# A change to a kernel

A Trainium2 kernel in raw Bass. Each change is traced through the code before it is run; then its result is given, and at the end why.

## The inputs

From the reference program:

~~~python
D_MODEL = 1024
BATCH = 1
SEQ = 256
DEPTH = 2
GRID_W = 64
CTX_LEN = 256
N_MIXERS = 2
GLA_HEADS = 4
GLA_DK = D_MODEL // 2
GLA_DV = D_MODEL
GLA_DK_HEAD = GLA_DK // GLA_HEADS
GLA_DV_HEAD = GLA_DV // GLA_HEADS
GLA_LOW_RANK = 16
GLA_GATE_NORM = 16.0
GLA_CHUNK = 64
ROPE_BASE = 10000.0
NA_HEADS = 16
NA_HEAD_DIM = D_MODEL // NA_HEADS
NA_KH = 8
NA_KW = 16
D_FF = 2816
CONV_W = 3
EPS = 1e-6
DEPTH_2 = 1
N_META = 16
D_MIX = D_MODEL
D_HYENA = D_MIX // 2
D_HGRN = D_MIX - D_HYENA
HYENA_ORDER = 2
SHORT_CONV = 3
FILTER_EMB = 33
FILTER_BANDS = (FILTER_EMB - 1) // 2
FILTER_HIDDEN = 64
DECAY_TARGET = 1e-2
FAST_DECAY_PCT = 0.3
SLOW_DECAY_PCT = 1.5
HGRN_HEAD_DIM = 128
HGRN_HEADS = D_HGRN // HGRN_HEAD_DIM
CHUNK = 64
N_GROUPS = 8
EXPERTS_PER_GROUP = 8
N_EXPERTS = N_GROUPS * EXPERTS_PER_GROUP
TOP_K = 2
D_EXPERT = D_MODEL // 2
MOE_BLOCK = 128
D_HYENA_PROJ = (HYENA_ORDER + 1) * D_HYENA
D_HGRN_PROJ = 5 * D_HGRN
D_IN_PROJ = D_HYENA_PROJ + D_HGRN_PROJ
def setup_inputs(seed=0):
    out = dict(first_inputs(seed))
    for name, value in second_inputs(seed + 1).items():
        if name != "x":
            out[name + "_2"] = value
    return out
def setup_inputs(seed=0):
    import zlib
    import numpy as np
    out = dict(_drawn_inputs(seed))
    spreads = {}
    factors = {'norm1_g': 3.395,
     'norm2_g': 3.411,
     'ffn_conv_b': 3.646,
     'gla_a_b': 3.18,
     'gla_norm_g': 5.121,
     'na_rpb': 7.567,
     'conv_b_2': 2.674,
     'filt_freq_2': 6.135,
     'hyena_norm_2': 5.34,
     'lb_fwd_2': 8.0,
     'lb_bwd_2': 8.0,
     'hgrn_norm_2': 6.954,
     'norm_mix_2': 3.166,
     'norm_ffn_2': 4.088,
     'norm_final_2': 5.642}
    for name, (base, spread) in spreads.items():
        noise = np.random.default_rng([zlib.crc32(name.encode()), seed]).standard_normal(out[name].shape)
        drawn = base * np.exp(spread * noise) if base else spread * noise
        out[name] = __import__('jax').numpy.asarray(drawn.astype(out[name].dtype))
    for name, factor in factors.items():
        out[name] = (out[name] * factor).astype(out[name].dtype)
    return out
~~~

## The kernel

This version passes the check below. Parts that the changes do not touch are left out, as marked.

~~~python
from contextlib import ExitStack
import numpy as np
import concourse.bass as bass
from concourse import mybir
F32 = mybir.dt.float32
F32R = mybir.dt.float32r
I32 = mybir.dt.int32
U32 = mybir.dt.uint32
ALU = mybir.AluOpType
ACT = mybir.ActivationFunctionType
AX_X = mybir.AxisListType.X
P = 128
# ... lines 13 to 16 left out
D_FF = 2816
FC = D_FF // P
# ... lines 19 to 31 left out
W_GLA, W_FFN, W_NA = 8, FC + DC, 12
# ... lines 33 to 47 left out
COLS = [("c2", 2 * DC), ("n1", 2 * DC), ("n2", 2 * DC), ("fin", DC), ("ada_b", 2 * 48),
        ("fcw", 2 * 3 * FC), ("fcb", 2 * FC), ("gab", 2 * HEADS), ("gng", 2),
# ... lines 50 to 56 left out
KA_N = 6 * 128
# ... lines 58 to 62 left out
def first_block_slabs(d):
# ... lines 64 to 70 left out
    def ffn(l):
        for j in range(FC // 2):
# ... lines 73 to 78 left out
        for m in range(DC):
            out.append(([(0, P, cols(d["ffn_w_out"][l], P * m, P))], FC, P, ("ffn_out_mm", 8 * l + m + 1)))
# ... lines 81 to 94 left out
def build(nc, d, out):
    ctx = ExitStack()
    with ctx:
# ... lines 98 to 107 left out
        S = Sems()
        pb = [ctx.enter_context(nc.psum_tensor(f"bank{i}", [P, 512], F32)) for i in range(8)]
# ... lines 110 to 116 left out
        ka = sb("ka", [P, KA_N])
# ... lines 118 to 142 left out
        ident = ka[:, 0:128]
        m_half = [ka[:, 128:256], ka[:, 384:512]]
        m_cross = [ka[:, 256:384], ka[:, 512:640]]
        striu = ka[:, 640:768]
# ... lines 147 to 160 left out
        g_h_lo, g_w_hi = tr(DC, TT), [tr(DC, 256) for _ in range(2)]
# ... lines 162 to 166 left out
        f_act, f_t1 = t(FC, TT), t(4, TT)
        f_at = t.at[0]
        t = carve(tensor=arena_r)
        f_lo = t(FC, TT)
        t.at[0] = f_at
        h_hi = t(DC, TT)
        f_hi_rest = carve(f_at - 4 * TT, tensor=arena_r)(FC - DC, TT)
        W_HALF, W_OUT = DC * 256, FC * P
        w_at = AW - 3 * W_HALF
        assert f_at + DC * TT <= w_at and f_at - 4 * TT + (FC - DC) * TT <= w_at - 320
# ... lines 177 to 254 left out
        for name, k in (("ada", ADA_N), ("gla", 6), ("gla_out", 2), ("ffn0", FC // 2 + ADA_N), ("ffn0_out", DC), ("na", 6), ("na_out", 2),
# ... lines 256 to 265 left out
        def ada_slab(g):
            s = g % ADA_N
            return FIRST["ada"] + s if g < ADA_N else FIRST["ffn0"] + min(2 * s + 1, FC // 2 + ADA_N - 1)
# ... lines 269 to 322 left out
        def _(sp):
# ... lines 324 to 326 left out
                if n == out2_slab:
                    sp.wait_ge(S["spec_mm"], 12)
                for o, wd, view in parts:
                    sp.dma_start(place[n][:, :, o:o + wd], view).then_inc(S[landed[n][0]], 16)
            weights = (d["w_gate_2"], d["w_up_2"], d["w_down_2"])
            def load(n):
                if n < NSLOT:
                    sp.wait_ge(S[first_free[n][0]], first_free[n][1])
                elif (n - NSLOT) % 3 < 2:
                    sp.wait_ge(S["gu_mm"], (n - NSLOT) // 3 + 1)
                else:
                    sp.wait_ge(S["down_mm"], (n - NSLOT) // 3 + 1)
                sp.dma_start(e_slot[n % NSLOT], weights[n % 3][n // 3, :, :]).then_inc(S[e_in[n % NSLOT][0]], 16)
            for n in range(3 * GE * MIDDLE):
                load(n)
            sp.wait_ge(S["tables"], 1)
            table = r_tab.bitcast(I32)
            n_extra = sp.value_load(table[0:1, EXTRA:EXTRA + 1], min_val=0, max_val=EXTRA)
            with sp.Fori(0, EXTRA) as j:
                with sp.If(j < n_extra):
                    e = sp.value_load(table[0:1, bass.ds(j, 1)], min_val=0, max_val=NE - 1)
                    sp.wait_ge(S["gu_mm"], GE * MIDDLE)
                    sp.wait_ge(S["down_mm"], GE * MIDDLE)
                    sp.wait_ge(S["x_done"], j + 1)
                    for part in range(3):
                        v = weights[part][bass.ds(e, 1), :, :].rearrange("o p n -> p (o n)")
                        sp.dma_start(e_slot[part], v).then_inc(S["x_in"], 16)
            sp.wait_ge(S["x_done"], n_extra + 1)
            for n in range(3 * GE * MIDDLE, 3 * NE):
                load(n)
            sp.wait_ge(S["out_set"], 1)
            sp.dma_start(out[0:P, :], r_h2[:, 0, :]).then_inc(S["stored"], 16)
            sp.wait_ge(S["stored"], 32)
        @block.gpsimd
        def _(pool):
            pool.dma_start(xT[:, :, :], d["xT"].rearrange("(c p) t -> p c t", p=P)).then_inc(S["xT_in"], 16)
            for i, n in enumerate((1024, 256, 128, 512)):
                pool.memset(ones[:, i, :], 1.0 / n).then_inc(S["ones_set"], 1)
            pool.memset(one1[:, :], 1.0).then_inc(S["ones_set"], 1)
            pool.memset(ada_sc, 0.0).then_inc(S["sc_zero"], 1)
            pool.memset(eps[:, :], EPS).then_inc(S["ones_set"], 1)
            pool.wait_ge(S["gate_y"], 8)
            pool.memset(ada_sc, 0.0).then_inc(S["sc_zero"], 1)
            pool.wait_ge(S["na_v_mm"], 16)
            pool.memset(n_bias[:, :, :], 0.0).then_inc(S["zeroed"], 1)
            pool.wait_ge(S["zeroed"], 1)
            for i in range(2 * NA_H):
                if i >= 4:
                    pool.wait_ge(S["na_add"], i - 3)
                pool.dma_start(n_bias[:, i % 4, 0:NT], d["na_bias"][i // 2, i % 2]).then_inc(S[f"na_bias_in{i % 4}"], 16)
            pool.wait_ge(S["ffn_out_mm"], 2 * DC)
            pool.dma_start(zT[:, :, 0:N_META], d["metaT"].rearrange("(c p) t -> p c t", p=P)).then_inc(S["meta_in"], 16)
            pool.dma_start(f_z[0:EMB, :], d["k_zT"]).then_inc(S["b2_in"], 16)
            pool.dma_start(f_w12[0:EMB, 0, :], d["filt_w1_2"]).then_inc(S["b2_in"], 16)
            pool.dma_start(f_w12[0:HID, 1, :], d["filt_w2_2"]).then_inc(S["b2_in"], 16)
            pool.wait_ge(S["ffn_out_x"], 3 * DC)
            pool.dma_start(q_scan, d["k_scan2"][:, 0:2 * T2]).then_inc(S["b2_in"], 16)
            pool.dma_start(q_mask, d["k_scan2"][:, 2 * T2:2 * T2 + 2 * P].rearrange("p (a n) -> p a n", n=P)).then_inc(S["b2_in"], 16)
            pool.wait_ge(S["fin_h"], DC)
            for i, (t0, n) in enumerate(TTILE):
                pool.dma_start(w_dft[0:n, i, :], d["k_dft"][t0:t0 + n, :]).then_inc(S["dft_in"], 16)
            for i in range(6):
                f0, n = FT[i % 3]
                pool.dma_start(w_inv[0:n, i, :], d["k_idft"][(i // 3) * NF + f0:(i // 3) * NF + f0 + n, :]).then_inc(S["dft_in"], 16)
            pool.wait_ge(S["mix_h"], DC)
            pool.wait_ge(S["sq_used"], norms["hyena"][0])
            for i, (t0, n) in enumerate(TTILE):
                pool.dma_start(win[i][0:n, :], d["k_win"][t0:t0 + n, :]).then_inc(S["filt_in"], 16)
            pool.wait_ge(S["hg_v_mm"], 8)
            w3 = d["filt_w3_2"].rearrange("p (r o n) -> r p o n", r=2, n=HY)
            for r in range(2):
                pool.dma_start(fw[HID * r:HID * r + HID, :, :], w3[r]).then_inc(S["filt_in"], 16)
            pool.wait_ge(S["spec_mm"], 12)
            pool.wait_ge(S["o_mm"], A_O + HEADS)
            pool.dma_start(kr, d["k_route"]).then_inc(S["route_in"], 16)
            pool.dma_start(wr, d["w_route"].rearrange("(c p) n -> p c n", p=P)).then_inc(S["route_in"], 16)
            pool.dma_start(gains, d["k_gains"]).then_inc(S["route_in"], 16)
        @block.tensor
        def _(pe):
            mm = pe.matmul
# ... lines 407 to 412 stand in the diff
                mm(pb[bank][:, 0:T], ON[n], sq[:, (q0 + c) % 2, 0:T], start=c == 0, stop=c == chunks - 1).then_inc(S["sq_used"], 1)
            def norm_sum(name, chunks, bank, T, n):
                for c in range(chunks):
                    norm_chunk(name, c, chunks, bank, T, n)
            def residual_norm(name, m, T):
                if m >= 1:
                    norm_chunk(name, m - 1, DC, 7, T, 1024)
                if m == DC - 1:
                    norm_chunk(name, m, DC, 7, T, 1024)
            def split_mm(out, w_hi_, w_lo_, x_hi_, x_lo_, start, stop):
                mm(out, w_hi_, x_hi_, start=start, stop=False)
                mm(out, w_hi_, x_lo_, start=False, stop=False)
                return mm(out, w_lo_, x_hi_, start=False, stop=stop)
            def ffn(l, T, norm):
                for i in range(FC):
                    wl = halves_of(place_r[in_slab(l, i // 2)], i % 2)
                    pe.wait_ge(S["w_lo"], W_GLA + (W_FFN + W_NA) * l + i + 1)
                    for a in range(2):
                        b = (2 * i + a) % 6
                        if i >= 3:
                            pe.wait_ge(S["ffn_act" if a else "ffn_conv"], 22 * l + i - 2)
                        for c in range(DC):
                            if i + a == 0:
                                pe.wait_ge(S["h_lo"], DC * (2 * l + 1) + c + 1)
                            last = split_mm(pb[b][:, 0:T], w_hi[i % 3][:, c, a, :], wl[:, c, a, :], h_hi[:, c, 0:T], hT_r[:, c, 0:T],
                                            c == 0, c == DC - 1)
                        last.then_inc(S["ffn_in_mm"], 1)
                    if l == 0:
                        if i % 2 == 0:
                            ada_rows(ADA_N + i // 2)
                        else:
# ... lines 444 to 449 stand in the diff
                    pe.wait_ge(S["w_lo"], W_GLA + (W_FFN + W_NA) * l + FC + m + 1)
                    if m >= 4:
                        pe.wait_ge(S["ffn_out_x"], 16 * l + halves * (m - 3))
                    for c in range(FC):
                        if m == 0:
                            pe.wait_ge(S["f_lo"], FC * l + c + 1)
                        last = split_mm(pb[m % 4][:, 0:T], wo_hi[m % 2][:, c, :], place_r[FIRST[f"ffn{l}_out"] + m][:, c, :], f_hi(c, T), f_lo[:, c, 0:T],
                                        c == 0, c == FC - 1)
                    last.then_inc(S["ffn_out_mm"], 1)
                    if l == 0 and m == 0:
                        ada_turn(2 * ADA_N - 1)
                    if l == 0 and m == 1:
                        pe.wait_ge(S["ada_mod"], 2 * ADA_N)
                    residual_norm(norm, m, T)
            def project(slab, src, T, ahead, per, norm):
                for m in range(DC):
                    w = got(FIRST[slab] + m // 4)
                    if m >= 4:
                        pe.wait_ge(S["proj_x"], ahead + per * (m - 3))
                    for c in range(DC):
                        last = mm(pb[m % 4][:, 0:T], w[:, c, 128 * (m % 4):128 * (m % 4) + 128], src(c),
                                  start=c == 0, stop=c == DC - 1)
                    last.then_inc(S["proj_mm"], 1)
                    residual_norm(norm, m, T)
            def ada_rows(g):
                w = got(ada_slab(g))
                pe.wait_ge(S["sc_ready"], g // ADA_N + 1)
                if g >= 2:
                    pe.wait_ge(S["ada_row"], g - 1 if g < ADA_N else g)
                for c in range(DC):
                    for j in range(4):
                        last = mm(ada_rows_bank(g)[32 * j:32 * j + 32, 0:P], ada_sc[:, c, :], w[:, c, P * j:P * j + P], start=c == 0, stop=c == DC - 1,
                                  skip_group_check=True)
                last.then_inc(S["ada_mm"], 1)
            def ada_turn(g):
                pe.wait_ge(S["ada_row"], g + 1)
                if g >= 2:
                    pe.wait_ge(S["ada_mod"], g - 1 if g < ADA_N else g)
                pe.transpose(ada_bank(g)[:, 0:P], ada_rows_sb[g // ADA_N][:, g % 2, :], ident).then_inc(S["ada_tr"], 1)
            pe.wait_ge(S["ones_set"], 6)
            norm_sum("n1_0", DC, 7, TT, 1024)
            pe.wait_ge(S["ka_in"], 16)
            for g in range(ADA_N):
                ada_rows(g)
                if g >= 1:
                    ada_turn(g - 1)
            ada_turn(ADA_N - 1)
            def rope_turn(u):
                pe.wait_ge(S["gla_qk_ev"], u + 1)
                if u >= 2:
                    pe.wait_ge(S["rope_s"], u - 1)
                mm(pb[4 + u % 2][:, 0:NT], kg[:, 0:128], g_qk[:, u, 0:NT], start=True, stop=True).then_inc(S["rope_mm"], 1)
            pe.wait_ge(S["gla_in"], 80)
            for u in range(8):
                k = u // 2
                wh, wl, o = g_w_hi[k % 2], half(place_r[FIRST["gla"] + k // 2], k % 2), 128 * (u % 2)
                pe.wait_ge(S["w_lo"], k + 1)
                if u >= 4:
                    pe.wait_ge(S["gla_qk_ev"], u - 3)
                for c in range(DC):
                    if u == 0:
                        pe.wait_ge(S["h_lo"], c + 1)
                    last = split_mm(pb[u % 4][:, :], wh[:, c, o:o + 128], wl[:, c, o:o + 128], g_h_hi[:, c, :], g_h_lo[:, c, :], c == 0, c == DC - 1)
                last.then_inc(S["gla_qk_mm"], 1)
                if u >= 1:
                    rope_turn(u - 1)
            rope_turn(7)
            pe.wait_ge(S["gla_qk_ev"], 8)
            for k in range(4, 8):
                wh, wl = g_w_hi[k % 2], half(place_r[FIRST["gla"] + k // 2], k % 2)
                pe.wait_ge(S["w_lo"], k + 1)
                for u in range(4):
                    if k == 6:
                        pe.wait_ge(S["gla_v_ev"], u + 1)
                    for c in range(DC):
                        last = split_mm(pb[u][:, 256 * (k % 2):256 * (k % 2) + 256], g_h_hi[:, c, 128 * u:128 * u + 128], g_h_lo[:, c, 128 * u:128 * u + 128],
                                        wh[:, c, :], wl[:, c, :], c == 0, c == DC - 1)
                    last.then_inc(S["gla_v_mm"], 1)
            pe.wait_ge(S["rope_s"], 8)
            for dr in range(2):
                for c in range(DC):
                    last = mm(pb[6 + dr][32 * dr:32 * dr + 16, :], g_aw1[:, dr, c, :], hT[:, c, :], start=c == 0, stop=c == DC - 1)
                last.then_inc(S["gla_v_mm"], 1)
            pe.wait_ge(S["gla_v_ev"], 10)
            def gate_logits(hd):
                h, dr = hd // 2, hd % 2
                if hd >= 1:
                    pe.wait_ge(S["gl_min"], hd)
                mm(pb[0][:, :], g_aw2[32 * dr:32 * dr + 16, 128 * h:128 * h + 128], g_low[32 * dr:32 * dr + 16, :], start=True, stop=True)\
                    .then_inc(S["gl_mm"], 1)
            def scan_head(cf, hd):
                h, dr, p = hd // 2, hd % 2, hd % 2
                n = hd
                pe.wait_ge(S["decayed"], 6 * (n + 1))
                if n >= 1:
                    pe.wait_ge(S["att_cp"], n)
                for tt, (t0, m) in enumerate(cf.tiles):
                    last = mm(pb[2][0:m, P * tt:P * tt + m], cf.e2[:, p, t0:t0 + m], cf.tg[:, p, t0:t0 + m], start=True, stop=True)
                if n >= 1:
                    pe.wait_ge(S["kd_cp"], n)
                if hd >= 3 and dr:
                    pe.wait_ge(S["rstd_ready"], norms[cf.norm(h - 1)][1] + 1)
                for i, (t0, m) in enumerate(cf.tiles):
                    last = pe.transpose(pb[3][0:m, 128 * i:128 * i + 128], cf.tm[:, p, t0:t0 + m], ident)
                last.then_inc(S["kd_tr"], 1)
                if h >= 1:
                    pe.wait_ge(S["o_ev"], 2 * h)
                for tt, (t0, m) in enumerate(cf.tiles[:cf.nc_ // 2]):
                    last = mm(pb[7][0:m, P * tt:P * tt + m], cf.dk[:, p, t0:t0 + m], cf.dm[:, p, t0:t0 + m], start=True, stop=True)
                last.then_inc(S["att_mm"], 1)
            def scan_norm(cf, h, hd):
                pe.wait_ge(S["kd_cp"], hd + 1)
                norm_sum(cf.norm(h), cf.DV // 128, 3, cf.T, cf.DV)
            def scan_updates(cf, hd):
                h, dr = hd // 2, hd % 2
                pe.wait_ge(S["kd_cp"], hd + 1)
                for i, c in enumerate(cf.order[dr][:-1]):
                    _, m, tt, p0 = cf.chunks[c]
                    u = u_ahead(cf, hd) + i
                    if u >= 2:
                        pe.wait_ge(S["state"], u - 1)
                    mm(pb[4 + u % 2][:, 0:cf.DV], cf.kdt[p0:p0 + m, tt, :], cf.vv(tt, p0, m, h), start=True, stop=True)\
                        .then_inc(S["u_mm"], 1)
            def scan_out(cf, h):
                pe.wait_ge(S["att_cp"], 2 * h + 2)
                pe.wait_ge(S["state"], u_ahead(cf, 2 * h + 2))
                for e in range(cf.DV // 128):
                    if h >= 1 and e == 0:
                        pe.wait_ge(S["o_ev"], 2 * h)
                    for tt, (t0, tn) in enumerate(cf.tiles):
                        terms = [(t0, tn, cf.v(tt, 0, tn, h, e), cf.att[0:tn, dr, P * tt:P * tt + tn]) for dr in range(2)]
                        for ci, (c0, m, ct, _) in enumerate(cf.chunks):
                            for dr in range(2):
                                if ct == tt and ci != cf.order[dr][0]:
                                    terms.append((c0, m, cf.S[:, dr, ci, 128 * e:128 * e + 128], cf.e3[:, two(h, dr), c0:c0 + m]))
                        for i, (c0, m, l, r) in enumerate(terms):
                            last = mm(pb[6 + e][:, c0:c0 + m], l, r, start=i == 0, stop=i == len(terms) - 1, skip_group_check=True)
                last.then_inc(S["o_mm"], 1)
            gate_logits(0)
            gate_logits(1)
            for hd in range(8):
                scan_head(G, hd)
                if hd + 2 < 8:
                    gate_logits(hd + 2)
                if hd >= 1:
                    pe.wait_ge(S["gla_r_ev"], hd)
                w = got(FIRST["gla"] + 4 + hd // 4)
                for c in range(DC):
                    last = mm(pb[1][:, :], w[:, c, 128 * (hd % 4):128 * (hd % 4) + 128], hT[:, c, :], start=c == 0, stop=c == DC - 1)
                last.then_inc(S["gla_r_mm"], 1)
                if hd >= 2 and hd % 2 == 0:
                    scan_norm(G, hd // 2 - 1, hd)
                scan_updates(G, hd)
                if hd % 2:
                    scan_out(G, hd // 2)
            scan_norm(G, HEADS - 1, 7)
# ... lines 606 to 613 stand in the diff
                for u in range(8):
                    k = 4 * part + u // 2
                    wh, wl, o = w_half[k % 3], half(place_r[FIRST["na"] + k // 2], k % 2), 128 * (u % 2)
                    pe.wait_ge(S["w_lo"], W_GLA + W_FFN + k + 1)
                    if u >= 4:
                        pe.wait_ge(S[name + "_ev"], u - 3)
                    elif part:
                        pe.wait_ge(S["na_q_ev"], u + 5)
                    for c in range(DC):
                        if part + u == 0:
                            pe.wait_ge(S["h_lo"], 2 * DC + c + 1)
                        last = split_mm(pb[u % 4][:, 0:T], wh[:, c, o:o + 128], wl[:, c, o:o + 128], h_hi[:, c, 0:T], hT_r[:, c, 0:T],
                                        c == 0, c == DC - 1)
                    last.then_inc(S[name + "_mm"], 1)
            for k in range(8, 12):
                wh, wl = w_half[k % 3], half(place_r[FIRST["na"] + k // 2], k % 2)
                pe.wait_ge(S["w_lo"], W_GLA + W_FFN + k + 1)
                for u in range(4):
                    if k == 8:
                        pe.wait_ge(S["na_k_ev"], u + 5)
                    elif k == 10:
                        pe.wait_ge(S["na_v_ev"], u + 1)
                    for c in range(DC):
# ... lines 637 to 642 stand in the diff
                p0 = 64 * (h % 2)
                if i >= 3:
                    pe.wait_ge(S["na_add"], i - 2)
                mm(NA_BANK[i % 3][:, :], n_q[p0:p0 + 64, h // 2, 128 * qt:128 * qt + 128], n_k[p0:p0 + 64, h // 2, :], start=True, stop=True)\
                    .then_inc(S["na_s_mm"], 1)
            def na_out(i):
                h = i // 2
                pe.wait_ge(S["na_pt"], i + 1)
                if i >= 2:
                    pe.wait_ge(S["na_o_ev"], i - 1)
                p0 = 64 * (h % 2)
                for k in range(4):
                    last = mm(pb[4 + i % 2][p0:p0 + 64, 0:128], n_v[:, k, 64 * h:64 * h + 64], n_pt[:, i % 2, 128 * k:128 * k + 128], start=k == 0, stop=k == 3)
                last.then_inc(S["na_o_mm"], 1)
            na_scores(0)
            na_scores(1)
            for i in range(2 * NA_H):
                if i + 2 < 2 * NA_H:
                    na_scores(i + 2)
                pe.wait_ge(S["na_p"], i + 1)
                if i >= 2:
                    pe.wait_ge(S["na_pt"], i - 1)
                for k in range(4):
                    last = pe.transpose(pb[2 + i % 2][:, 128 * k:128 * k + 128], n_s[:, i % 3, 128 * k:128 * k + 128], ident)
                last.then_inc(S["na_tr"], 1)
                if i >= 1:
                    na_out(i - 1)
            na_out(2 * NA_H - 1)
# ... lines 671 to 681 stand in the diff
                    k = 2 * slab + u // 2
                    wh, wl, o = w_half[k % 3], half(place_r[FIRST["in2"] + k // 2], k % 2), 128 * (u % 2)
                    pe.wait_ge(S["w_lo"], W_IN2 + k + 1)
                    if u >= 4:
                        pe.wait_ge(S[ev], ahead + u - 3)
                    elif prev:
                        pe.wait_ge(S[prev[0]], prev[1] - 3 + u)
                    for c in range(DC):
                        if slab + u == 0:
                            pe.wait_ge(S["h_lo"], 4 * DC + c + 1)
                        last = split_mm(pb[u % 4][:, 0:T2], wh[:, c, o:o + 128], wl[:, c, o:o + 128], h2_hi[:, c, :], h2_lo[:, c, :],
                                        c == 0, c == DC - 1)
                    last.then_inc(S[name], 1)
            in2(0, 12, "hy_mm", "hy_conv", None)
            pe.wait_ge(S["b2_in"], 80)
            mm(pb[4][0:HID, 0:T2], f_w12[0:EMB, 0, :], f_z[0:EMB, :], start=True, stop=True).then_inc(S["filt_mm"], 1)
            in2(3, 8, "hg_mm", "hg_ev", ("hy_conv", 12))
            in2(5, 4, "hg_mm", "hg_ev", ("hg_ev", 8), 8)
            pe.wait_ge(S["filt_sin"], 1)
            mm(pb[5][0:HID, 0:T2], f_w12[0:HID, 1, :], f_h[0:HID, :], start=True, stop=True).then_inc(S["filt_mm"], 1)
            pe.wait_ge(S["hg_ev"], 12)
            for k in range(12, 16):
                wh, wl = w_half[k % 3], half(place_r[FIRST["in2"] + k // 2], k % 2)
                pe.wait_ge(S["w_lo"], W_IN2 + k + 1)
                for u, (t0, m) in enumerate(H_TILES if k < 14 else H_TILES[:2]):
                    b = (u if k < 14 else 3 * (u + 1))
                    for c in range(DC):
                        last = split_mm(pb[b][0:m, 256 * (k % 2):256 * (k % 2) + 256], h2_hi[:, c, t0:t0 + m], h2_lo[:, c, t0:t0 + m],
                                        wh[:, c, :], wl[:, c, :], c == 0, c == DC - 1)
                    last.then_inc(S["hg_v_mm"], 1)
            def head_scores(h):
                tb, tm, tg, e2, e3, qe3 = q_set[h % 2]
                pe.wait_ge(S["decayed"], A_DECAYED + 5 * (h + 1))
                if h >= 1:
                    pe.wait_ge(S["att_cp"], A_ATT + h)
                late = CH // 2
                for dr in range(2):
                    for tt in range(2):
                        o, t0 = P * (2 * dr + tt), P * tt
                        x = late * (1 - dr)
                        mm(pb[2][:, o:o + P].rearrange("p (c n) -> p c n", n=CH)[:, :, x:x + late], e2[:, dr, t0:t0 + P],
                           tg[:, dr, t0:t0 + P].rearrange("p (c n) -> p c n", n=CH)[:, :, x:x + late], start=True, stop=True)
                        for c in range(2):
                            r0 = CH * c + late * dr
                            last = mm(pb[2][r0:r0 + late, o + r0:o + r0 + late], e2[:, dr, t0 + r0:t0 + r0 + late], tg[:, dr, t0 + r0:t0 + r0 + late],
                                      start=True, stop=True, skip_group_check=True)
                last.then_inc(S["att_mm"], 1)
                if h >= 1:
                    pe.wait_ge(S["kd_cp"], A_KD + h)
                    pe.wait_ge(S["state"], A_STATE + 7 * h)
                for dr in range(2):
                    for tt in range(2):
                        o, t0 = P * (2 * dr + tt), N_META + P * tt
                        pe.transpose(pb[3][:, o:o + P], tm[:, dr, t0:t0 + P], ident)
                pe.transpose(pb[5][0:N_META, 3 * P:4 * P], tm[:, 0, 0:N_META], ident).then_inc(S["kd_tr"], 1)
            def head_updates(h):
                pe.wait_ge(S["kd_cp"], A_KD + h + 1)
                v = q_v[:, :, P * h:P * h + P]
                mm(pb[4][:, 0:P], q_kdt[0:N_META, 4, :], v[0:N_META, 2, :], start=True, stop=True)
                for c, dr in ((0, 0), (1, 0), (2, 0), (3, 1), (2, 1), (1, 1)):
                    p0, (b, i) = CH * (c % 2), H_U[dr][c]
                    u = mm(pb[b][:, P * i:P * i + P], q_kdt[p0:p0 + CH, 2 * dr + c // 2, :], v[p0:p0 + CH, c // 2, :], start=True, stop=True)
                    if dr and c < 3:
                        u.then_inc(S["u_mm"], 1)
            def head_out(h):
                tb, tm, tg, e2, e3, qe3 = q_set[h % 2]
                bank = pb[6 + h % 2]
                pe.wait_ge(S["att_cp"], A_ATT + h + 1)
                pe.wait_ge(S["state"], A_STATE + 7 * (h + 1))
                if h >= 2:
                    pe.wait_ge(S["gate_y"], A_GATE + 2 * (h - 1))
                for tt in range(2):
                    o = P * tt
                    for dr in range(2):
                        mm(bank[:, o:o + P], q_att[:, 2 * dr + tt, :], q_v[:, tt, P * h:P * h + P], start=dr == 0, stop=False, skip_group_check=True)
                    terms = [(c, dr, H_FROM[dr][c]) for dr in range(2) for c in (2 * tt, 2 * tt + 1) if c in H_FROM[dr]]
                    for i, (c, dr, st) in enumerate(terms):
                        r0 = CH * (c % 2)
                        last = mm(bank[r0:r0 + CH, o:o + P], qe3[:, dr, CH * c:CH * c + CH], q_S[:, st, :], start=False, stop=i == len(terms) - 1,
                                  skip_group_check=True)
# ... lines 762 to 812 left out
            for h in range(HEADS):
                pe.wait_ge(S["gate_y"], A_GATE + 2 * HEADS)
                for tt in range(2):
                    o = 256 * (h % 2) + P * tt
                    last = pe.transpose(pb[6 + h // 2][:, o:o + P], q_g[:, tt, P * h:P * h + P], ident)
                last.then_inc(S["kd_tr"], 1)
            pe.wait_ge(S["spec_ev"], 12)
            for od in range(2):
                turn_b, dft_b, inv_b = HY_BANKS[od]
                for c in range(HC):
                    if od:
                        pe.wait_ge(S["hy_z"], c + 1)
                    for i, (t0, n) in enumerate(TTILE):
                        last = pe.transpose(pb[turn_b[i]][0:n, 128 * c:128 * c + 128], hy_u[:, c, t0:t0 + n], ident)
# ... lines 827 to 858 left out
            def residual_and_scan(b):
                i, hf = TH[b]
                t0 = N_META + P * i
                for c in range(4):
                    last = mm(pb[b][:, P * c:P * c + P], zT[:, 4 * hf + c, t0:t0 + P], ident, start=c == 0, stop=False, skip_group_check=True)
# ... lines 864 to 878 left out
            for b, (i, hf) in enumerate(TH):
                pe.wait_ge(S["h2_set"], i + 6)
                for c in range(4):
                    last = pe.transpose(pb[4 + b][:, P * c:P * c + P], r_h2[:, i, 512 * hf + P * c:512 * hf + P * c + P], ident)
# ... lines 883 to 907 left out
            def sgt_turn(buf, n):
                for i in range(2):
                    last = pe.transpose(pb[5][0:n, P * i:P * i + P], r_Sg[:, buf, i, 0:n], ident)
# ... lines 911 to 917 left out
            def hid_turn(b):
                for a in range(2):
                    last = pe.transpose(pb[2][:, 64 * a:64 * a + 64], e_hid[0:64, b, P * a:P * a + P], ident[0:64, 0:64])
# ... lines 921 to 982 left out
            with pe.Fori(0, EXTRA) as j:
                with pe.If(j < n_extra):
# ... lines 985 to 995 left out
                    for a in range(2):
                        last = mm(pb[2][:, 64 * a:64 * a + 64], e_hid[0:64, 1, P * a:P * a + P], ident[0:64, 0:64], start=True, stop=True)
# ... lines 998 to 1010 left out
        def _(act):
# ... lines 1012 to 1022 left out
            act.dma_start(ka[:, :], d["k_a"]).then_inc(S["ka_in"], 16)
# ... lines 1024 to 1038 left out
            def copies(n, mmsem, evsem, bank, dst, func=ACT.Copy, scale=None, ahead=0):
                for u in range(n):
                    act.wait_ge(S[mmsem], ahead + u + 1)
                    o = dst(u)
                    b = bank(u)
                    A(o, b, func, **({} if scale is None else {"scale": scale(u)})).then_inc(S[evsem], 1)
            def copy(mmsem, count, evsem, bank, dst, func=ACT.Copy, **kw):
                act.wait_ge(S[mmsem], count)
                A(dst, bank, func, **kw).then_inc(S[evsem], 1)
# ... lines 1048 to 1053 left out
            def squares(name, chunks, src, made=None):
                q0, _ = norms[name]
                for c in range(chunks):
                    square(q0, c, src(c), made)
            def root_factor(name, chunks, bank, T):
# ... lines 1059 to 1064 left out
                A(rstd[:, 0:T], pb[bank][:, 0:T], ACT.Ln, bias=eps[:, 0:1]).then_inc(S["rstd_ln"], 1)
# ... lines 1066 to 1102 left out
            def ffn_out_prepared(l, T):
                ffn_w_out_hi(l, 0)
                act.wait_ge(S["ffn_in_mm"], 44 * (l + 1))
                act.wait_ge(S["ffn_act"], 22 * (l + 1))
                for c in range(FC):
                    A(f_hi(c, T), f_act[:, c, 0:T], ACT.Copy).then_inc(S["f_hi"], 1)
                ffn_w_out_hi(l, 1)
            def ffn_out(l, T, name, made):
                q0, _ = norms[name]
# ... lines 1112 to 1115 left out
            def ffn(l, T):
                if l == 0:
                    ada_condition(1)
                for i in range(FC):
                    if i + 2 < FC:
# ... lines 1121 to 1123 left out
                    if i >= 4:
                        act.wait_ge(S["ffn_act"], 22 * l + i - 3)
                    A(f_t1[:, i % 4, 0:T], pb[2 * i % 6][:, 0:T], ACT.Identity, bias=col("fcb", FC * l + i),
                      scale=col("fcw", (3 * l + 1) * FC + i)).then_inc(S["ffn_mid"], 1)
# ... lines 1128 to 1464 left out
        def _(dve):
# ... lines 1466 to 1487 left out
            def residual(m, mmsem, done, bank, T, l, part, ahead=0):
                dve.wait_ge(S[mmsem], ahead + m + 1)
                for hf in range(T // NT):
                    v = xT[:, m, NT * hf:NT * hf + NT]
                    STT(out=v, in0=pb[bank][:, NT * hf:NT * hf + NT], scalar=mod[:, l, 8 * part + m, hf:hf + 1], in1=v,
# ... lines 1493 to 1516 left out
            def ffn(l, T):
                for c in range(DC):
                    h_rest(2 * l + 1, c, hT[:, c, 0:T], hT_r[:, c, 0:T], h_hi[:, c, 0:T])
                def conv(i):
                    dve.wait_ge(S["ffn_mid"], 22 * l + i + 1)
                    taps(f_t1[:, i % 4, 0:T], pb[2 * i % 6][:, 0:T], col("fcw", 3 * l * FC + i), col("fcw", (3 * l + 2) * FC + i),
                         T // NT, "ffn_conv")
                for i in range(FC):
                    if i + 2 < FC:
# ... lines 1526 to 1529 left out
                    TTn(f_act[:, i, 0:T], f_t1[:, i % 4, 0:T], pb[2 * i % 6 + 1][:, 0:T], ALU.mult).then_inc(S["ffn_act"], 1)
# ... lines 1531 to 1533 left out
                for c in range(FC):
                    dve.wait_ge(S["f_hi"], FC * l + c + 1)
# ... lines 1536 to 1641 left out
            def mask_scores(cf, hd):
# ... lines 1643 to 1648 left out
                for m, bank in ((m_half[dr], 2), (m_cross[dr], 7)):
                    step(dve.copy_predicated(cf.att[:, dr, 0:k * P].rearrange("p (a n) -> p a n", n=P),
                                             m.bitcast(U32).unsqueeze(1).to_broadcast([P, k, P]),
                                             pb[bank][:, 0:k * P].rearrange("p (a n) -> p a n", n=P)))
# ... lines 1653 to 2101 left out
def channel_columns(i):
# ... lines 2103 to 2110 left out
    return np.ascontiguousarray(np.concatenate([c(parts[n], HID if n in ("fb1", "fb2", "ffr") else P) for n, _ in COLS]).T)
# ... lines 2112 to 2194 left out
~~~

## The check

Each version is built for the chip and then run in the instruction-level simulator with its race detector on. The run must end, and the outputs must be finite and agree with the reference within bounds. A version can fail by a data race, a semaphore race, a deadlock, NaN or inf, wrong values, a read of memory that it has not written, or a refusal by the build. The simulator fills memory that was never written with NaN and refuses most reads of bytes that still belong to an earlier tile.

## Change 1, to the kernel above

~~~diff
--- before.py
+++ after.py
@@ -407,6 +407,9 @@
             def got(n):
                 pe.wait_ge(S[landed[n][0]], landed[n][1])
                 return place[n]
+            def idle_products(n, bank):
+                for _ in range(n):
+                    mm(pb[bank][:, :], ident, ka[:, 0:512], start=True, stop=True)
             def norm_chunk(name, c, chunks, bank, T, n):
                 q0, _ = norms[name]
                 pe.wait_ge(S["sq_ready"], q0 + c + 1)
@@ -444,6 +447,7 @@
                             ada_turn(ADA_N + i // 2)
                         if i == FC - 1:
                             ada_rows(2 * ADA_N - 1)
+                idle_products(6 - l, 6)
                 pe.wait_ge(S["ffn_act"], 22 * l + FC)
                 halves = 2 if T == TT else 1
                 for m in range(DC):
@@ -606,8 +610,10 @@
             pe.wait_ge(S["gate_y"], 8)
             project("gla_out", lambda k: g_qk[:, 4 * (k % 2) + k // 2, :], TT, 0, 2, "n2_0")
             pe.wait_ge(S["proj_x"], 2 * DC)
+            idle_products(7, 6)
             pe.wait_ge(S["rstd_ready"], norms["n2_0"][1] + 1)
             ffn(0, TT, "n1_1")
+            idle_products(9, 6)
             pe.wait_ge(S["rstd_ready"], norms["n1_1"][1] + 1)
             pe.wait_ge(S["ffn_out_x"], 2 * DC)
             for part, (name, T) in enumerate((("na_q", NT), ("na_k", TT))):
@@ -637,6 +643,7 @@
                         last = split_mm(pb[u][:, 256 * (k % 2):256 * (k % 2) + 256], h_hi[:, c, 128 * u:128 * u + 128], hT_r[:, c, 128 * u:128 * u + 128],
                                         wh[:, c, :], wl[:, c, :], c == 0, c == DC - 1)
                     last.then_inc(S["na_v_mm"], 1)
+            idle_products(9, 7)
             pe.wait_ge(S["na_v_ev"], 8)
             def na_scores(i):
                 h, qt = i // 2, i % 2
@@ -671,11 +678,14 @@
             pe.wait_ge(S["na_o_ev"], 2 * NA_H)
             project("na_out", lambda k: n_o[:, k, :], NT, 2 * DC, 1, "n2_1")
             pe.wait_ge(S["proj_x"], 3 * DC)
+            idle_products(4, 6)
             pe.wait_ge(S["rstd_ready"], norms["n2_1"][1] + 1)
             ffn(1, NT, "fin")
             pe.wait_ge(S["ffn_out_x"], 3 * DC)
+            idle_products(5, 6)
             pe.wait_ge(S["rstd_ready"], norms["fin"][1] + 1)
             norm_sum("mix", DC, 7, T2, 1024)
+            idle_products(6, 6)
             pe.wait_ge(S["rstd_ready"], norms["mix"][1] + 1)
             def in2(slab, units, name, ev, prev, ahead=0):
                 for u in range(units):
~~~

### Trace

1. Hunks in order.
 - A helper `idle_products(n, bank)`: n fp32 products, `ident` by `ka[:, 0:512]`, into all of `pb[bank]`, start and stop set, no wait and no increment.
 - In PE `ffn`, 6 - l products into bank 6, after the FC loop and before the `ffn_act` wait.
 - 7 into bank 6 before the n2_0 `rstd_ready` wait; 9 into bank 6 after `ffn(0)`.
 - 9 into bank 7 after the NA v products.
 - 4 into bank 6 before n2_1; 5 before fin; 6 after the mix `norm_sum`.

2. Operands. `ka` is [128, 768], so 0:512 is in bounds; `KA_N = 6 * 128`. One DMA fills it (`ka_in`, 16), and PE runs `pe.wait_ge(S["ka_in"], 16)` before its first ada rows. Output is [128, 512] fp32 = 2 KiB, exactly one bank; stationary [128, 128], moving 512 columns: legal.

3. The helper waits on nothing, so every other engine's use of the target bank must already be finished by an earlier PE wait. Which uses of bank 6 are open at the end of the FC loop of `ffn(0)`?

4. The FC products use b = (2i+a)%6: i=0 gives 0,1; i=10 gives 2,3; i=21 gives 0,1. Banks 0 to 5 are all in rotation, with conv and gate readers on ACT and DVE. The ada work in the same loop therefore belongs in 6 and 7. The definitions of `ada_rows_bank` and `ada_bank` are left out, so both placements need testing.

5. ADA_N: `ada_rows(ADA_N + i // 2)` covers 11 groups over even i, and `ada_rows(2 * ADA_N - 1)` is the twelfth, so ADA_N = 12. For g >= 12, `ada_rows(g)` waits `ada_row` >= g (previous rows read) and `ada_turn(g)` waits `ada_mod` >= g (previous turn read). Both are single-buffered. `ada_rows(g+1)` does not wait for `ada_mod` >= g+1, so rows and turns cannot share a bank without overwriting columns 0:P of a turn still being read. Hence one is in 6 and the other in 7.

6. Last trip, i=21: `ada_turn(22)` waits `ada_row` >= 23 and `ada_mod` >= 22, then transposes. Next `ada_rows(23)` waits `ada_row` >= 23, writes four 32-row groups over eight chunks, and increments `ada_mm` to 24. Immediately afterwards come six `idle_products` into `pb[6][:, :]`.

7. If rows are in bank 6: the reader that raises `ada_row` to 24 can only begin after `ada_mm` = 24, which fires as rows 23 finish. PE's wait for `ada_row` >= 24 is in `ada_turn(23)`, called after m == 0 of the output loop. The idle products start with no such wait. They overwrite columns 0:128 with `ident.T @ ka[:, 0:128]` while the copy out is due or under way.

8. If turns are in bank 6: turn 22 is read before `ada_mod` reaches 23, and PE first waits for `ada_mod` >= 23 in that same later `ada_turn(23)`. The idle products are unordered with that read too. The `ada_mod` >= 24 wait at m == 1, just before `residual_norm` writes bank 7, suggests turns in 7 and rows in 6, so step 7 is the likelier case.

9. Does any neighbouring wait close it? The FC loop's last waits are `ffn_act`/`ffn_conv` >= 19 and `w_lo`; neither mentions the ada reader of group 23. `pe.wait_ge(S["ffn_act"], 22 * l + FC)` comes after the idle products. Here PE order protects only PE's writes (rows, turns, idle products) against each other. The Trainium skill (PSUM page) says two engines on one bank and quadrant at once is a collision and needs a semaphore guard by bank.

10. l = 1: no ada work in this call, and PE passed `ada_mod` >= 24 in `ffn(0)`, so bank 6 has no ada reader there.

11. The other calls. Before n2_0: `gate_y` >= 8 and `proj_x` >= 16 have passed, so the GLA output in 6 appears consumed. After `ffn(0)`: `ada_turn(23)` waited `ada_row` >= 24 and m == 1 waited `ada_mod` >= 24, so 6 is free of ada work.

12. Bank 7 after NA v: `norm_sum` for n1_1 used 7, and its `rstd_ready` was awaited before the projections; v products use 0 to 3. Before n2_1, `na_o_ev` >= 32 covers all NA outputs and, through their chain, the scores. At fin and mix, the norm bank is 7 and idle writes go to 6, whose later user comes from PE itself.

13. Ranking. The unguarded write to bank 6 after `ada_rows(23)` is a write against another engine's read with no order under either placement. Wrong modulation values could follow, but the race detector should report the unordered accesses first. The forecast is a data race on PSUM bank 6 in the first FFN.

Verdict before the run: it fails with a data race (chance of passing: 5 in 100).

### Result

The version failed with a data race.

~~~text
PsumBankConflict: PSUM bank conflict (core 0): Activation READ(bank6) and the earlier PE WRITE(bank6) both use PSUM bank 6, partitions 0-31, and nothing orders them: the earlier instruction is PE instruction #2948 and engine Activation is only synchronized with PE instructions through #2942.
Prior Instruction I-4139 :  PE Matmult out=[dt.float32@bank6_set:[[512, 128], [1, 512]]] in=[dt.float32@s_ka_set:[[768, 128], [1, 512]], dt.float32@s_ka_set:[[768, 128], [1, 128]]] start_tensor_calc=True stop_tensor_calc=True tile_size=(128, 128) tile_position=(0, 0) 
Current Instruction I-14303 : ACT Activation wait:S[ada_tr]>=22 out=[dt.float32@s_rstd_set+128:[[512, 128], [1, 128]]] in=[dt.float32@bank6_set:[[512, 128], [1, 128]], 0, 1, 0] func=ActivationFunctionType.Copy  update:S[ada_row]++1
~~~

## Trying a fix

Step 7 found it: the earlier PE write, #2948, is the last of `ffn(0)`'s six `idle_products` into bank 6; Activation's read, with `ada_tr` >= 22 and `ada_row`++1, copies rows 23. The products need a bank whose reader is already awaited: bank 3, guarded by `ffn_act`.

~~~diff
--- before.py
+++ after.py
@@ -448,5 +448,6 @@
                         if i == FC - 1:
                             ada_rows(2 * ADA_N - 1)
-                idle_products(6 - l, 6)
+                pe.wait_ge(S["ffn_act"], 22 * l + FC - 2)
+                idle_products(6 - l, 3)
                 pe.wait_ge(S["ffn_act"], 22 * l + FC)
                 halves = 2 if T == TT else 1
~~~

Bank 3 was last filled at i = 19, and a trip 22 would reuse it behind this same `ffn_act` count, 22 * l + 20. The later wait for 22 * l + 22 already requires that count, so no deadlock is added. Output m = 3 overwrites bank 3 in PE order. Bank 6 keeps rows 23. The remaining risk is a second race at another idle run, where left-out readers of banks 6 and 7 matter; their printed waits look sufficient. Chance of passing: 90 in 100.

The patched version passed the check.

The patched version passed, simulator only and not on a chip. This cures the fault: the products leave bank 6, and their wait covers bank 3's gate reader. The added wait holds the products until the gate of i = 19 is done; the FC loop already waited for the gates up to i = 18. That the read "copies rows 23" and that the earlier write is "the last" of six rest on left-out lines and instruction counts; both are likely. No run tested the other idle calls alone.

## Why change 1 failed

The deciding rule is the bank rule of the Trainium skill's PSUM page: two engines that use one bank and quadrant need a semaphore between them. The products write all 128 partitions, so they meet the copy of the rows in every quadrant that it reads. Before the change, PE's `ada_row` >= 24 wait in `ada_turn(2 * ADA_N - 1)` came before any later write to bank 6. The page reports an error and wrong read data on a collision; even without an overlap, a product that lands before the copy replaces the rows, so a chip could compute wrong modulation values (not run).

The trace in hindsight. The forecast was right. Steps 6 and 7 decided it.

Step 9 calls `ffn_act`/`ffn_conv` >= 19 and `w_lo` the loop's last waits. The waits of `ada_turn(22)` and `ada_rows(23)` come after them, the last being `ada_row` >= 23. That covers the copy of group 22 and not of group 23, so the conclusion stands.

Step 12 says "`norm_sum` for n1_1 used 7". That norm comes from `norm_chunk` through `residual_norm`; the bank, 7, is right.

Steps 5, 7 and 8 inferred the placement because `ada_rows_bank` and `ada_bank` are left out. The message, whose read raises `ada_row`, settles that bank 6 holds rows, the case of step 7. Steps 11 and 12 rested partly on left-out consumers. The patched version keeps the other idle calls, and the simulator found no fault in them.

To carry over. When filler products are added to PE, check that PE's earlier waits order them after every other engine's open read or write in the PSUM bank and quadrants that they write, including the readers of side work such as the `ada` rows issued just before them.
